# A change to a kernel

A Trainium2 kernel in raw Bass. Each change is traced through the code before it is run; then its result is given, and at the end why.

## The inputs

From the reference program:

~~~python
D_MODEL = 1024
BATCH = 1
SEQ = 128
DEPTH = 2
DEC_BATCH = 1
DEC_SEQ = 512
PAST_LEN = 128
GRID_W = 64
ROPE_BASE = 10000.0
EPS = 1e-6
Q_BLOCK = 128
H_M = 4
DK_M = 64
DV_M = 128
MLSTM_CHUNK = 64
F_BIAS = 3.0
H_A = 8
Q_RANK = 384
KV_RANK = 256
NOPE_A = 64
ROPE_A = 32
V_A = 64
H_D = 4
DK_D = 64
DV_D = 128
D_FF = 4 * D_MODEL
IN_SPLITS = (H_M * DK_M, H_M * DK_M, H_M * DV_M, H_M * DV_M, 4 * H_M,
             Q_RANK, KV_RANK, ROPE_A,
             H_D * 2 * DK_D, H_D * 2 * DK_D, H_D * DV_D,
             3 * D_MODEL)
IN_COLS = (2 * H_M * DK_M + 2 * H_M * DV_M + 4 * H_M + Q_RANK + KV_RANK + ROPE_A
           + 4 * H_D * DK_D + H_D * DV_D + 3 * D_MODEL)
kernel_name = "hybrid_mlstm_mla_diffattn_dit_step"
~~~

The reference program's inputs, by name, type and shape:

~~~text
x_prompt: float32 [1, 128, 1024]
x_sample: float32 [1, 512, 1024]
c: float32 [1, 1024]
cache_mla_ckv: float32 [1, 2, 128, 256]
cache_mla_krope: float32 [1, 2, 128, 32]
cache_diff_k: float32 [1, 2, 128, 4, 128]
cache_diff_v: float32 [1, 2, 128, 4, 128]
state_mlstm_C: float32 [1, 2, 2, 4, 64, 128]
state_mlstm_n: float32 [1, 2, 2, 4, 64]
state_mlstm_m: float32 [1, 2, 2, 4]
c_ctx: float32 [1024]
w_mod: float32 [2, 1024, 6144]
b_mod: float32 [2, 6144]
norm1_g: float32 [2, 1024]
w_in: float32 [2, 1024, 6832]
mlstm_gate_b: float32 [2, 16]
mlstm_norm_g: float32 [2, 512]
mla_q_norm_g: float32 [2, 384]
mla_w_q_up: float32 [2, 384, 768]
mla_kv_norm_g: float32 [2, 256]
mla_w_kv_up: float32 [2, 256, 1024]
diff_lambda: float32 [2, 4, 64]
diff_norm_g: float32 [2, 512]
w_br_mlstm: float32 [2, 512, 1024]
w_br_mla: float32 [2, 512, 1024]
w_br_diff: float32 [2, 512, 1024]
w_out: float32 [2, 1024, 1024]
norm2_g: float32 [2, 1024]
w_ff1: float32 [2, 1024, 4096]
w_ff2: float32 [2, 4096, 1024]
final_norm_g: float32 [1024]
~~~

## The kernel

This version passes the check below. Parts that the changes do not touch are left out, as marked.

~~~python
import math
from contextlib import ExitStack
import numpy as np
import concourse.bass as bass
from concourse import mybir
D = 1024
CTX, LAT, PAST = 128, 512, 128
DEPTH = 2
T = CTX + LAT
TK = T + PAST
HALF = T // 2
P = 128
KD = D // P
H_M, DK_M, DV_M = 4, 64, 128
H_A, NOPE, ROPE, V_A = 8, 64, 32, 64
Q_RANK, KV_RANK = 384, 256
KQ, KKV = Q_RANK // P, KV_RANK // P
H_D, DK_D, DV_D = 4, 64, 128
D_FF = 4 * D
EPS = 1e-6
GRID_W = 64
ROPE_BASE = 10000.0
# ... lines 23 to 29 stand in the diff
FIRST_BLOCK, DENSE = {}, 0
for _name, _n in STAGES:
    FIRST_BLOCK[_name] = DENSE
    DENSE += _n
BLOCKS = MOD_BLOCKS + DENSE
# ... lines 35 to 43 stand in the diff
              ("ma", H_A * 5), ("merge_a", 16),
              ("dv", 2), ("dq", 4), ("dk", 4), ("da", H_D * 10), ("merge_d", 16),
              ("wout", 8), ("norm2", 1), ("ff", 64)]
FIRST_USE, USES = {}, 0
for _name, _n in USE_STAGES:
    FIRST_USE[_name] = USES
    USES += _n
# ... lines 51 to 53 left out
for _name, _n in SPLIT_STAGES:
# ... lines 55 to 57 left out
FIRST_SQ, SQUARES = {}, 0
for _name, _n in SQ_STAGES:
    FIRST_SQ[_name] = SQUARES
    SQUARES += _n
FIRST_SQ_USED, SQ_USED = {}, 0
for _name, _n in SQ_STAGES:
# ... lines 64 to 69 left out
    at, out = 0, {}
# ... lines 71 to 73 left out
    return out, at
SMALL, SMALL_W = _columns([("bmod", 48), ("n1", 8), ("n2", 8), ("ng_m", 4), ("ng_q", KQ), ("ng_kv", KKV),
                           ("ng_d", 4), ("gb", 2), ("m0row", 1), ("m0", UNITS), ("lam", 256), ("lam_init", 2),
# ... lines 77 to 83 stand in the diff
    d, h = divmod(u, H_M)
    return d, h, 64 * (h % 2), h // 2, 32 * d + h
def trunk(nc, xT, condT, consts, small_d, past_d, w_d, yT, o_ckv, o_kr, o_dk, o_dv, o_C, o_n, o_m):
# ... lines 87 to 89 left out
    with ctx:
        base = [(nc.sbuf_base + 63) // 64 * 64]
        def at(name, shape, offset, dt=f32):
            return nc.alloc_sbuf_tensor_at(name, shape, dt, offset=offset)
        def sb(name, shape, dt=f32):
            off = base[0]
            base[0] += (int(np.prod(shape[1:])) * 4 + 63) // 64 * 64
            return at(name, shape, off, dt)
        def sem(name):
            return ctx.enter_context(nc.semaphore(name))
        x = sb("x", [P, KD, T])
        act_hi, act_lo = sb("act_hi", [P, KD, T], f32r), sb("act_lo", [P, KD, T], f32r)
        raw = sb("raw", [P, RAW, BLK])
        w_hi, w_lo = sb("w_hi", [P, SPLIT, BLK], f32r), sb("w_lo", [P, SPLIT, BLK], f32r)
        y_at = base[0]
        y = sb("y", [P, KD, T])
# ... lines 106 to 115 stand in the diff
        stage = sb("stage", [P, 2, T])
        A0 = base[0]
        qm, km = at("qm", [P, 2, T], A0), at("km", [P, 2, T], A0 + 5120)
# ... lines 119 to 130 left out
        acq = at("acq", [P, KQ, T], A0 + 35840)
# ... lines 132 to 143 left out
        two = ctx.enter_context(nc.psum_tensor("two", [P, 2, 512], f32))
        last_two = ctx.enter_context(nc.psum_tensor("last_two", [P, 2, 512], f32))
        one = [last_two[:, b, :] for b in range(2)]
        def c_(name, rows_=slice(0, P)):
            return cst[rows_, CONST[name][0]:CONST[name][1]]
# ... lines 149 to 155 stand in the diff
        C0 = s_("C0").rearrange("p (a e) -> p a e", e=DV_M)
        g_half, g_diff, neg_lam = cols[:, 0:4], cols[:, 4:8], cols[:, 8:9]
        lam_tmp = cols[:, 9:12]
        neg_max, row_sum = cols[:, 12:16], cols[:, 16:20]
        raw_loaded = [sem(f"raw_loaded{i}") for i in range(RAW)]
        mod_block_used = sem("mod_block_used")
        split_ready, block_used = sem("split_ready"), sem("block_used")
        ready, free = [sem("ready_a"), sem("ready_b")], [sem("free_a"), sem("free_b")]
# ... lines 164 to 169 stand in the diff
        sq_ready, sq_used = sem("sq_ready"), sem("sq_used")
        rs_ready, rs_used = sem("rs_ready"), sem("rs_used")
        whole, hi_done, lo_done = sem("whole"), sem("hi_done"), sem("lo_done")
        src_ready = sem("src_ready")
        vm_ready, qk_ready, mo_ready = sem("vm_ready"), sem("qk_ready"), sem("mo_ready")
        gate_rows, soft_rows, rows_ready, expm_ready = sem("gate_rows"), sem("soft_rows"), sem("rows_ready"), sem("expm_ready")
        colsT_ready, colsT_copied = sem("colsT_ready"), sem("colsT_copied")
        bc_ready, bc_copied, w_inter_ready, qw_ready = sem("bc_ready"), sem("bc_copied"), sem("w_inter_ready"), sem("qw_ready")
        arg_ready, e_ready, a_ready, a_used = sem("arg_ready"), sem("e_ready"), sem("a_ready"), sem("a_used")
        num_ready, num_copied = sem("num_ready"), sem("num_copied")
        kw_ready, state_ready, state_copied = sem("kw_ready"), sem("state_ready"), sem("state_copied")
        rden_ready = sem("rden_ready")
        gate_ready, y_done = sem("gate_ready"), sem("y_done")
        past_loaded = sem("past_loaded")
        raw_kept, roped = sem("raw_kept"), sem("roped")
        kv_norm_done, k_rope_done, kn_copied = sem("kv_norm_done"), sem("k_rope_done"), sem("kn_copied")
        qnope_copied, v_copied = sem("qnope_copied"), sem("v_copied")
        maxed, exped, p_ready = sem("maxed"), sem("exped"), sem("p_ready")
        pT_ready, pT_copied, o_ready, o_copied = sem("pT_ready"), sem("pT_copied"), sem("o_ready"), sem("o_copied")
        relu_ready, relu_used = sem("relu_ready"), sem("relu_used")
        x_updated, y_final = sem("x_updated"), sem("y_final")
# ... lines 191 to 195 left out
        def wait_free(pe, l, i, more=0):
            pe.wait_ge(free[i % 2], l * (USES // 2) + more + i // 2 + 1)
        def wait_ready(e, l, i, more=0):
            e.wait_ge(ready[i % 2], l * (USES // 2) + more + i // 2 + 1)
# ... lines 200 to 206 left out
        LATE = 4
# ... lines 208 to 211 left out
        block = ctx.enter_context(nc.Block())
        @block.sync
        def _(sp):
# ... lines 215 to 237 stand in the diff
        @block.gpsimd
# ... lines 239 to 261 stand in the diff
            def block_start(l, b, more=0):
                pe.wait_ge(split_ready, l * DENSE + more + (b + 1 + RAW))
            def project(l, first_use, first_block, tiles, nk, hi, lo, n=HALF, arrived=None, more_b=0, more_u=0):
                for p in range(tiles * nk):
                    m, k = divmod(p, nk)
                    b, q = divmod(p, 8)
                    slot, col = (first_block + b) % SPLIT, P * q
                    if q == 0:
                        block_start(l, first_block + b, more_b)
                    t, _, _ = buf(first_use + m)
# ... lines 272 to 275 left out
                    for h in range(2):
# ... lines 277 to 280 left out
                        if q == 0 and h == 0:
                            first.then_inc(block_used, 1)
                        mm(ps, wh, al, start=False, stop=False)
                        last = mm(ps, wl, ah, start=False, stop=k == nk - 1)
                    if k == nk - 1:
                        last.then_inc(ready[(first_use + m) % 2], 1)
            def project_tokens(l, first_use, first_block, arrived=None):
# ... lines 288 to 290 left out
                for b in range(4):
                    block_start(l, first_block + b)
                    slot = (first_block + b) % SPLIT
                    if arrived is not None:
                        pe.wait_ge(lo_done, arrived(2 * b + 1))
                    for t in range(5):
                        for kk in range(2):
                            k = 2 * b + kk
# ... lines 299 to 305 stand in the diff
                        if b == 3 and t in (1, 4):
                            last.then_inc(ready[t // 4], 1)
            def sums(l, use, first_sq, n, per_layer=SQUARES, off=0):
                wait_free(pe, l, use, off)
                for k in range(n):
                    sum_step(l, use, first_sq, n, k)
            def sum_step(l, use, first_sq, n, k):
                t, b, _ = buf(use)
                pe.wait_ge(sq_ready, l * SQUARES + first_sq + k + 1)
                for h in range(2):
                    last = mm(t[:, h, 0:HALF], ones, sq[:, k % 2, h * HALF:(h + 1) * HALF],
                              start=k == 0, stop=k == n - 1)
                last.then_inc(ready[b] if k == n - 1 else sq_used, 1)
            def head_sums(l, name, heads):
                for h in heads:
                    n = HEAD_NORMS[name] + h
                    pe.wait_ge(sq_ready, l * SQUARES + FIRST_SQ[name] + h + 1)
                    if h >= 2:
                        pe.wait_ge(head_sum_free, l * 8 + n - 1)
                    for a in range(2):
# ... lines 326 to 338 stand in the diff
                    for g in range(2):
                        if head_norm and p == 0:
                            head_sums(l, head_norm, (2 * g, 2 * g + 1))
                        project(l, u + g, b + g, 1, KD, act_hi, act_lo)
                    project(l, u + 2, b + 2, 2, 4, o_hi, o_lo,
                            arrived=(lambda k: l * SPLITS + FIRST_SPLIT[split_name] + k + 1) if p == 0 else None)
            def attend(l, name, maps, unit0, head0, q_of, k_of, v_of, heads, prob, probT):
                units = [(h, t) for h in range(heads) for t in range(5)]
                def scores(i):
# ... lines 348 to 350 left out
                    for m in range(maps):
                        use = FIRST_USE[name] + maps * i + m
                        wait_free(pe, l, use)
                        ps, b, _ = buf(use)
                        n = (k1 - k0) // (1 if t == LATE else 2)
                        for c in range((k1 - k0) // n):
                            last = mm(ps[:, c, 0:n], q_of(h, m)[:, q0:q1], k_of(h, m)[:, k0 + c * n:k0 + c * n + n],
                                      start=True, stop=True)
                        last.then_inc(ready[b], 1)
                def turn(i):
# ... lines 361 to 364 left out
                    src = prob[:, maps * (i % 2), :]
                    for c in range(1 if t == LATE else 5):
                        out = two[:, 0, P * c:P * c + P] if c < 4 else two[:, 1, 0:P]
                        last = nc.tensor.transpose(out, src[:, P * c:P * c + P], ident)
                    last.then_inc(pT_ready, 1)
                def values(i):
# ... lines 371 to 375 left out
                    if t == LATE:
                        last = mm(one[1][0:m, 0:CTX], v_of(h, 0), probT[:, i % 2, 0, :], start=True, stop=True)
                    else:
                        for c in range(5):
                            last = mm(one[0][0:m, P * t:P * t + P], v_of(h, c + 1), probT[:, i % 2, c, :],
                                      start=c == 0, stop=c == 4)
                    last.then_inc(o_ready, 1)
# ... lines 383 to 390 left out
            pe.wait_ge(cst_loaded, 32)
            pe.wait_ge(started, 1)
# ... lines 393 to 412 stand in the diff
                    mm(two[:, 1, ROWS * t:ROWS * t + ROWS], rows[0][:, P * t:P * t + P], ident[0:ROWS, 0:ROWS],
                       start=True, stop=True)
                for j in range(2):
                    last = mm(two[:, 0, P * j:P * j + P], km[:, j, 0:CTX], ident, start=True, stop=True)
                last.then_inc(colsT_ready, 1)
                def broadcast(u):
                    if u == 0:
# ... lines 420 to 426 stand in the diff
                def span(u, j):
                    if j == LATE:
                        return 0, CTX
                    return (CTX + P * j, T) if u < H_M else (CTX, CTX + P * (j + 1))
                def m_scores(i):
                    u, j = divmod(i, 5)
                    _, h, par, pair, _ = unit(u)
                    s0, _ = queries(j)
# ... lines 435 to 437 left out
                    t, b, _ = buf(use)
                    mm(t[:, 0, 0:q1 - q0], km[par:par + 64, pair, s0:s0 + P], qm[par:par + 64, pair, q0:q1],
                       start=True, stop=True).then_inc(ready[b], 1)
                def m_values(i):
                    u, j = divmod(i, 5)
                    d, h, par, pair, row = unit(u)
                    if j == 0:
                        pe.wait_ge(qw_ready, l * UNITS + u + 1)
                        if u:
                            pe.wait_ge(num_copied, l * UNITS + u)
# ... lines 448 to 458 left out
                    else:
                        mm(one[0][:, q0 - CTX:q1 - CTX], v, A, start=False, stop=j == 3)
                        mm(big[0][0:ROWS, 1, q0 - CTX:q1 - CTX], den_sel[:, u, :], A, start=False,
                           stop=u == UNITS - 1 and j == 3).then_inc(a_used, 1)
                broadcast(0)
                m_scores(0)
# ... lines 465 to 472 stand in the diff
                pe.wait_ge(mod_kept, l + 1)
                for u in range(UNITS):
                    _, h, _, _, _ = unit(u)
                    mm(two[0:DK_M, u // 4, P * (u % 4):P * (u % 4) + P], kw[:, u, :], vm[:, 0, P * h:P * h + P],
                       start=True, stop=True)
                    last = mm(one[1][0:DK_M, u:u + 1], kw[:, u, :], ones[:, 0:1], start=True, stop=True)
                last.then_inc(state_ready, 1)
# ... lines 480 to 482 left out
                for j in range(UNITS):
# ... lines 484 to 486 left out
                    t, b, _ = buf(use)
                    for h in range(2):
                        last = mm(t[:, h, 0:HALF], row_sel[:, u, :], rows[2][:, h * HALF:(h + 1) * HALF],
                                  start=True, stop=True)
                    last.then_inc(ready[b], 1)
# ... lines 492 to 503 left out
                for i in range(3):
# ... lines 505 to 507 left out
                    for tt in range(2):
                        t = 2 * i + tt
                        for kk in range(KKV):
# ... lines 511 to 516 left out
                            last = mm(ps[:, tt, :], ah, wl, start=False, stop=kk == KKV - 1)
# ... lines 518 to 543 left out
                            more_b=c * 16, more_u=c * 8)
            pe.wait_ge(layer_open, DEPTH + 1)
            sums(DEPTH, 0, 0, KD)
# ... lines 547 to 554 stand in the diff
                        act.wait_ge(sq_used, l * SQ_USED + FIRST_SQ_USED[first_sq] + k - 1)
                    f(sq[:, k % 2, :], ap, ACT.Square).then_inc(sq_ready, 1)
            def inverse_root(l, use, norm, n):
                t, b, _ = buf(use)
                act.wait_ge(rs_used, l * N_NORMS + norm + 1)
                wait_ready(act, l, use)
                f(two_parts(rs[:, :]), halves(t), ACT.Ln, bias=eps, scale=1.0 / n).then_inc(free[b], 1)
                act.drain()
                f(rs[:, :], rs[:, :], ACT.Exp, scale=-0.5).then_inc(rs_ready, 1)
            def head_norms(l, name, tiles, hi, rounded, split_name):
                def square(h):
                    act.wait_ge(src_ready, l * 16 + HEAD_NORMS[name] + h + 1)
                    f(sq[:, h % 2, :], tiles[:, h, :], ACT.Square).then_inc(sq_ready, 1)
                square(0)
                square(1)
                for h in range(4):
                    act.wait_ge(rs_used, l * N_NORMS + NORMS[name] + h + 1)
# ... lines 572 to 584 left out
            def merge(l, name, first_gate):
                for m in range(8):
                    use = FIRST_USE[name] + 4 * (m // 2) + m % 2
                    wait_ready(act, l, use)
                    act.wait_ge(y_done, l * 24 + first_gate + m + 1)
                    t, b, _ = buf(use)
                    f(two_parts(stage[:, m % 2, :]), halves(t), ACT.Tanh, scale=0.5).then_inc(free[b], 1)
                    act.drain().then_inc(gate_ready, 1)
            def attend(l, name, maps, unit0, heads, prob, probT, exp0):
                units = [(h, t) for h in range(heads) for t in range(5)]
                def exps(i):
# ... lines 596 to 598 left out
                    for m in range(maps):
                        use = FIRST_USE[name] + maps * i + m
                        ps, b, _ = buf(use)
# ... lines 602 to 604 left out
                        if t == LATE:
                            out, src = dst[:, 0:CTX], ps[:, 0, 0:CTX]
                        else:
                            out, src = two_parts(dst), halves(ps)
                        f(out, src, ACT.Exp, bias=neg_max[:, col:col + 1],
                          accum_out=row_sum[:, col:col + 1]).then_inc(free[b], 1)
                        act.drain().then_inc(exped, 1)
                def copyT(i):
# ... lines 613 to 617 left out
                    f(probT[:, i % 2, :, :].rearrange("p c q -> p (c q)")[:, 0:n],
                      two[:, :, :].rearrange("p a c -> p (a c)")[:, 0:n], ACT.Copy).then_inc(pT_copied, 1)
# ... lines 620 to 622 left out
                        exps(i + 1)
                    if i >= 1:
                        copyT(i - 1)
# ... lines 626 to 632 stand in the diff
                act.wait_ge(layer_open, l + 1)
# ... lines 634 to 640 stand in the diff
                wait_ready(act, l, FIRST_USE["mv"] + 1)
                f(vm[:, 0:2, :], big[0][:, :, :], ACT.Copy).then_inc(free[0], 1)
                f(vm[:, 2:4, :], big[1][:, :, :], ACT.Copy).then_inc(free[1], 1)
                f(vm[:, 4, :], two[:, 0, :], ACT.Copy).then_inc(vm_ready, 1)
# ... lines 645 to 649 left out
                f(rows[5][:, :], rows[5][:, :], ACT.Ln, bias=ones[0:ROWS, 0:1]).then_inc(soft_rows, 1)
                for name, n, dst, s in (("mq", 2, qm, DK_M ** -0.5), ("mk", 2, km, 1.0)):
                    for m in range(n):
                        wait_ready(act, l, FIRST_USE[name] + m)
                        t, b, _ = buf(FIRST_USE[name] + m)
                        f(two_parts(dst[:, m, :]), halves(t), ACT.Copy, scale=s).then_inc(free[b], 1)
                act.drain().then_inc(qk_ready, 1)
                for m in range(4):
# ... lines 658 to 663 stand in the diff
                act.dma_start(o_m[l, H_M:UNITS, :], rows[1][32:32 + H_M, 0:1]).then_inc(state_stored, 16)
                act.wait_ge(colsT_ready, l + 1)
                f(acol[:, :, :], two[:, 1, 0:5 * ROWS].rearrange("p (t r) -> p t r", r=ROWS), ACT.Copy)
                f(ktok[:, :], two[:, 0, 0:256], ACT.Copy)
                act.drain().then_inc(colsT_copied, 1)
                def unit_start(u):
                    _, h, par, pair, _ = unit(u)
                    act.wait_ge(bc_ready, l * UNITS + u + 1)
# ... lines 672 to 675 left out
                    act.drain().then_inc(bc_copied, 1)
                    if u:
                        act.wait_ge(num_ready, l * UNITS + u)
                    f(qw[par:par + 64, :], nMbc[par:par + 64, CTX:T], ACT.Exp, bias=s_("m0")[par:par + 64, u:u + 1])\
                        .then_inc(w_inter_ready, 1)
                def unit_end(u):
                    act.wait_ge(num_ready, l * UNITS + u + 1)
                    f(num_sb[:, u, CTX:T], one[0][:, :], ACT.Copy)
                    f(num_sb[:, u, 0:CTX], one[1][:, 0:CTX], ACT.Copy).then_inc(num_copied, 1)
                for i in range(40):
                    u, j = divmod(i, 5)
                    if j == 0:
# ... lines 688 to 693 stand in the diff
                unit_end(UNITS - 1)
                act.wait_ge(state_ready, l + 1)
                f(c_new[:, 0:4, :], two[0:DK_M, 0, :].rearrange("p (u e) -> p u e", e=DV_M), ACT.Copy)
                f(c_new[:, 4:8, :], two[0:DK_M, 1, :].rearrange("p (u e) -> p u e", e=DV_M), ACT.Copy)
                f(n_new[:, :], one[1][0:DK_M, 0:UNITS], ACT.Copy).then_inc(state_copied, 1)
# ... lines 699 to 701 left out
                for k in range(KQ):
                    wait_ready(act, l, FIRST_USE["acq"] + k)
                    t, b, _ = buf(FIRST_USE["acq"] + k)
                    f(two_parts(acq[:, k, :]), halves(t), ACT.Copy).then_inc(free[b], 1)
# ... lines 706 to 708 left out
                act.wait_ge(y_done, l * 24 + 8 + 2)
# ... lines 710 to 715 left out
                for k in range(KKV):
                    wait_ready(act, l, FIRST_USE["ckv"] + k)
                    t, b, _ = buf(FIRST_USE["ckv"] + k)
# ... lines 719 to 816 left out
        def _(dve):
# ... lines 818 to 821 left out
            def merge(l, name, first_gate, first):
                for m in range(8):
                    gate, use = first_gate + m, FIRST_USE[name] + 4 * (m // 2) + 2 + m % 2
                    dve.wait_ge(gate_ready, l * 24 + gate + 1)
                    wait_ready(dve, l, use)
                    t, b, _ = buf(use)
                    dst = y[:, m, :] if first else t1[:, :]
                    v.scalar_tensor_tensor(two_parts(dst), two_parts(stage[:, m % 2, :]), 1.0, halves(t), ALU.add,
                                           ALU.mult).then_inc(free[b], 1)
                    dve.drain()
                    if first:
                        dve.drain().then_inc(y_done, 1)
                    else:
                        v.tensor_tensor(y[:, m, :], y[:, m, :], t1[:, :], ALU.add).then_inc(y_done, 1)
                        dve.drain()
            def attend(l, name, maps, unit0, head0, heads, prob, exp0, out_of):
# ... lines 838 to 873 left out
                for i in range(-1, n + 3):
                    if i + 1 < n:
                        maxes(i + 1)
                    if 0 <= i < n:
                        normalise(i)
# ... lines 879 to 893 stand in the diff
            with dve.Fori(0, DEPTH) as l:
                dve.wait_ge(small_loaded, l * 16 + 16)
# ... lines 896 to 899 left out
                v.tensor_reduce(lam_tmp[:, 0:2], t2[:, 0:128].rearrange("p (a d) -> p a d", d=64), AX.X, ALU.add)\
# ... lines 901 to 907 left out
                def keep_mod(a, z, src, scale, j, g):
                    v.tensor_tensor(mod[:, a:z, :], src.rearrange("p (j g) -> p j g", g=2),
                                           s_("bmod")[:, a:z].unsqueeze(2).to_broadcast([P, z - a, 2]), ALU.add)
                    dve.drain()
                    v.scalar_tensor_tensor(scale[:, :, :], mod[:, 8 * j:8 * j + 8, :], 1.0,
                                           s_(g).unsqueeze(2).to_broadcast([P, KD, 2]), ALU.add, ALU.mult)
                    dve.drain()
                dve.wait_ge(rs_ready, l * N_NORMS + NORMS["norm1"] + 1)
# ... lines 916 to 923 stand in the diff
                            last = v.tensor_scalar(stage[:, k % 2, a:b], y[:, k, a:b], scale1[:, k, g:g + 1],
                                                   mod[:, k, g:g + 1], ALU.mult, ALU.add)
                        last.then_inc(whole, 1)
# ... lines 927 to 931 left out
                t, b, _ = buf(use)
                v.tensor_scalar(two_parts(rows[0][:, :]), halves(t)[0:ROWS], s_("gb")[0:ROWS, 0:1], None, ALU.add)
                v.tensor_scalar(two_parts(rows[1][:, :]), halves(t)[64:64 + ROWS], s_("gb")[64:64 + ROWS, 1:2], None,
                                ALU.add).then_inc(free[b], 1)
# ... lines 936 to 985 left out
                def product(i):
                    u, j = divmod(i, 5)
                    _, h, _, _, _ = unit(u)
                    use = FIRST_USE["ms"] + i
                    t, b, _ = buf(use)
# ... lines 991 to 993 left out
                    if i >= 2:
                        pu, pj = divmod(i - 2, 5)
                        if pj == LATE:
                            dve.wait_ge(num_ready, l * UNITS + pu + 1)
                        else:
                            dve.wait_ge(a_used, l * (4 * UNITS) + 4 * pu + pj + 1)
                    v.tensor_tensor(abuf[:, i % 2, 0:n], ebuf[:, i % 2, 0:n], t[:, 0, 0:n], ALU.mult)\
                        .then_inc(free[b], 1)
# ... lines 1002 to 1004 left out
                                        ebuf[:, i % 2, last_col:last_col + 1], None, ALU.mult).then_inc(kw_ready, 1)
                    dve.drain().then_inc(a_ready, 1)
# ... lines 1007 to 1014 stand in the diff
                        product(i)
                    else:
# ... lines 1017 to 1019 left out
                dve.wait_ge(num_ready, l * UNITS + UNITS)
# ... lines 1021 to 1030 left out
                dve.wait_ge(num_copied, l * UNITS + UNITS)
                for h in range(H_M):
                    for d in range(2):
                        u, use = h + H_M * d, FIRST_USE["mr"] + 2 * h + d
                        wait_ready(dve, l, use)
                        t, b, _ = buf(use)
# ... lines 1037 to 1182 left out
def _tiles(w, k0=None):
    kk, n = w.shape
    return w.reshape(kk // P, P, n // P, P).transpose(2, 1, 0, 3)
def _wide(w):
    kk, n = w.shape
    return w.reshape(kk // 256, 2, P, n // 512, 512).transpose(3, 0, 2, 1, 4).reshape(-1, P, BLK)
def _pairs(tiles):
    m, _, k, _ = tiles.shape
    s = tiles.transpose(0, 2, 1, 3).reshape(m * k // 8, 8, P, P)
    return s.transpose(0, 2, 1, 3).reshape(-1, P, BLK)
# ... lines 1193 to 1195 left out
def _blocks(i, l):
    w = i["w_in"][l]
    cut = np.cumsum([256, 256, 512, 512, 16, 384, 256, 32, 512, 512, 512])
    mq, mk, mv, mo, mg, acq, ckv, kr, dq, dk, dv, gates = np.split(w, cut, axis=1)
    mgp = np.zeros((D, P), w.dtype)
# ... lines 1201 to 1204 left out
    qu = i["mla_w_q_up"][l].reshape(Q_RANK, H_A, NOPE + ROPE)
    qn, qr = qu[:, :, :NOPE].reshape(Q_RANK, -1), qu[:, :, NOPE:].reshape(Q_RANK, -1)
    qs = _swap(qr, ROPE)
    qall = np.concatenate([qn, qr[:, :P], qs[:, :P], qr[:, P:], qs[:, P:]], axis=1)
    ku = i["mla_w_kv_up"][l].reshape(KV_RANK, H_A, NOPE + V_A)
    kn, kv = ku[:, :, :NOPE].reshape(KV_RANK, -1), ku[:, :, NOPE:].reshape(KV_RANK, -1)
    def merge(g, br):
# ... lines 1212 to 1226 stand in the diff
    s = np.zeros((P, SMALL_W), np.float32)
    def put(name, a, r=slice(0, P)):
        s[r, SMALL[name][0]:SMALL[name][1]] = a
    for name, key in (("bmod", "b_mod"), ("n1", "norm1_g"), ("n2", "norm2_g"), ("ng_m", "mlstm_norm_g"),
                      ("ng_q", "mla_q_norm_g"), ("ng_kv", "mla_kv_norm_g"), ("ng_d", "diff_norm_g")):
        put(name, _columns_of(i[key][l]))
# ... lines 1233 to 1246 left out
        d, h, par, pair, row = unit(u)
# ... lines 1248 to 1261 left out
def _constants():
    s = np.zeros((P, CONST_W), np.float32)
    def put(name, a, r=slice(0, P)):
        s[r, CONST[name][0]:CONST[name][1]] = a
    t = np.arange(LAT)
    row, col = (t // GRID_W).astype(np.float32), (t % GRID_W).astype(np.float32)
    for name, dim in (("d", DK_D), ("a", ROPE)):
# ... lines 1269 to 1272 left out
        put("cos_" + name, np.tile(np.concatenate([c, c]), (P // dim, 1)))
        sign = [z, -z] if name == "d" else [-z, z]
        put("sin_" + name, np.tile(np.concatenate(sign), (P // dim, 1)))
    p, q = np.arange(P)[:, None], np.arange(P)[None, :]
    put("mask_f", np.where(q >= p, 0.0, NEG))
    put("mask_b", np.where(q <= p, 0.0, NEG))
    put("ident", np.eye(P))
    put("ones", 1.0)
    den, rsel = np.zeros((P, UNITS, ROWS)), np.zeros((P, UNITS, P))
    for u in range(UNITS):
        den[:, u, unit(u)[4]] = 1.0
# ... lines 1284 to 1289 stand in the diff
    import concourse.bacc as bacc
    from concourse.bass_utils import run_bass_kernel_spmd as run
    i = {k: np.asarray(v) for k, v in inputs.items()}
    f32 = mybir.dt.float32
# ... lines 1294 to 1300 stand in the diff
        "in_w": np.stack([_blocks(i, l) for l in range(DEPTH)]),
    }
    outs = {"out_y": (P, KD, T), "out_ckv": (DEPTH, P, KKV, CTX), "out_kr": (DEPTH, ROPE, CTX),
            "out_dk": (DEPTH, P, 4, CTX), "out_dv": (DEPTH, CTX, 512), "out_C": (DEPTH, DK_M, UNITS, DV_M),
            "out_n": (DEPTH, DK_M, UNITS), "out_m": (DEPTH, UNITS, 1)}
# ... lines 1306 to 1319 left out
~~~

## The check

Each version is built for the chip and then run in the instruction-level simulator with its race detector on. The run must end, and the outputs must be finite and agree with the reference within bounds. A version can fail by a data race, a semaphore race, a deadlock, NaN or inf, wrong values, a read of memory that it has not written, or a refusal by the build. The simulator fills memory that was never written with NaN and refuses most reads of bytes that still belong to an earlier tile.

## Change 1, to the kernel above

~~~diff
--- before.py
+++ after.py
@@ -23,7 +23,8 @@
 UNITS = 2 * H_M
 ROWS = 32 + H_M
 BLK = 1024
-MOD_BLOCKS = 6 * D // P
+MOD_BLOCKS = 6 * D * KD // BLK
+MOD_CHUNKS = 6 * D // 512
 FF_CHUNKS = 4
 STAGES = [("mv", 4), ("mg", 1), ("mq", 2), ("mk", 2), ("mo", 4), ("acq", 3), ("merge_m", 12), ("ckv", 2), ("qup", 3), ("kr", 1), ("kvn", 1), ("kvv", 1), ("merge_a", 12),
           ("dv", 4), ("dq", 4), ("dk", 4), ("merge_d", 12), ("wout", 8), ("ff", 64)]
@@ -35,9 +36,15 @@
 RAW, SPLIT = 4, 2
 assert BLOCKS % RAW == 0 and DENSE % SPLIT == 0
 MOD_A, DENSE_A = 16, FIRST_BLOCK["acq"]
-RUNS = [("mod", MOD_A), ("dense", DENSE_A), ("mod", MOD_BLOCKS - MOD_A), ("dense", DENSE - DENSE_A)]
-BEFORE = [0, 0, MOD_A, DENSE_A]
-RUN_START = [0, MOD_A, MOD_A + DENSE_A, MOD_BLOCKS + DENSE_A]
+RUNS = [("mod", MOD_A - 4), ("dense", SPLIT), ("mod", 4), ("dense", DENSE_A - SPLIT),
+        ("mod", MOD_BLOCKS - MOD_A), ("dense", DENSE - DENSE_A)]
+PLACES = {"mod": [], "dense": []}
+ORDER = []
+for _kind, _n in RUNS:
+    for _ in range(_n):
+        PLACES[_kind].append(len(ORDER))
+        ORDER.append((_kind, len(PLACES[_kind]) - 1))
+assert len(ORDER) == BLOCKS
 USE_STAGES = [("norm1", 1), ("mv", 2), ("mg", 1), ("mq", 2), ("mk", 2), ("mo", 4),
               ("ms", UNITS * 5), ("acq", KQ), ("mr", UNITS), ("merge_m", 16),
               ("qn", 1), ("ckv", KKV), ("kn", 1), ("qup", 8), ("kr", 1), ("kvn", 4), ("kvv", 3),
@@ -77,7 +84,7 @@
                            ("fin", 8), ("n0", 4 * ROWS), ("C0", 4 * DV_M)])
 CONST, CONST_W = _columns([("cos_d", LAT), ("sin_d", LAT), ("cos_a", LAT), ("sin_a", LAT), ("mask_f", P),
                            ("mask_b", P), ("ident", P), ("ones", P), ("den_sel", UNITS * ROWS),
-                           ("row_sel", UNITS * P), ("eps", 1)])
+                           ("row_sel", UNITS * P), ("fold_sel", 4), ("eps", 1)])
 PAST_C, PAST_W = _columns([("ckv", KKV * PAST), ("kr", PAST), ("dk", 4 * PAST), ("dv", H_D * DV_D)])
 NEG = -1e30
 def unit(u):
@@ -106,10 +113,11 @@
         num_sb = at("num_sb", [P, UNITS, T], y_at)
         cst = sb("cst", [P, CONST_W])
         small = sb("small", [P, SMALL_W])
-        cond = sb("cond", [P, KD, 2])
+        cond = sb("cond", [P, KD, 32])
         mod = sb("mod", [P, 48, 2])
         scale1, scale2 = sb("scale1", [P, KD, 2]), sb("scale2", [P, KD, 2])
         cols = sb("cols", [P, 32])
+        mod_row = sb("mod_row", [P, 2, 256])
         rs = sb("rs", [P, T])
         sq = sb("sq", [P, 2, T])
         t1, t2 = sb("t1", [P, T]), sq[:, 1, :]
@@ -149,7 +157,7 @@
         def s_(name, rows_=slice(0, P)):
             return small[rows_, SMALL[name][0]:SMALL[name][1]]
         ones, ident = c_("ones"), c_("ident")
-        eps = c_("eps")
+        eps, fold_sel = c_("eps"), c_("fold_sel")
         den_sel = c_("den_sel").rearrange("p (u r) -> p u r", r=ROWS)
         row_sel = c_("row_sel", slice(0, ROWS)).rearrange("p (u c) -> p u c", c=P)
         n0 = s_("n0").rearrange("p (a r) -> p a r", r=ROWS)
@@ -164,6 +172,7 @@
         x_loaded, cst_loaded, small_loaded = sem("x_loaded"), sem("cst_loaded"), sem("small_loaded")
         layer_open, started = sem("layer_open"), sem("started")
         cond_done = sem("cond_done")
+        row_ready, row_copied, row_free = sem("row_ready"), sem("row_copied"), sem("row_free")
         silu_done, mod_kept = sem("silu_done"), sem("mod_kept")
         den_read = sem("den_read")
         head_sum, head_sum_free = sem("head_sum"), sem("head_sum_free")
@@ -215,23 +224,28 @@
             sp.dma_start(x[:, :, :], xT).then_inc(x_loaded, 16)
             sp.wait_ge(started, 1)
             with sp.Fori(0, DEPTH) as l:
-                for r, (kind, n) in enumerate(RUNS):
-                    def load(i, j, count, of_kind, before):
+                place = 0
+                for kind, n in RUNS:
+                    def load(place, i):
+                        of_kind, index = ORDER[place - RAW]
+                        index -= DENSE if place < RAW else 0
                         if of_kind == "mod":
-                            sp.wait_ge(mod_block_used, l * MOD_BLOCKS + count + before)
+                            sp.wait_ge(mod_block_used, l * MOD_BLOCKS + i + (index + 1))
                         else:
-                            sp.wait_ge(split_ready, l * DENSE + count + (before + RAW))
-                        slot = (RUN_START[r] + j) % RAW
-                        sp.dma_start(raw[:, slot, :], w_d[l, i + (RUN_START[r] + j)]).then_inc(raw_loaded[slot], 16)
-                    last_kind, last_n = RUNS[r - 1]
-                    before = BEFORE[r - 1] + last_n - RAW - (DENSE if r == 0 else 0)
-                    for j in range(RAW):
-                        load(0, j, j + 1, last_kind, before)
-                    with sp.Fori(0, n // RAW - 1) as i:
-                        for j in range(RAW):
-                            load(i * RAW + RAW, j, i * RAW, kind, BEFORE[r] + j + 1)
-                    for j in range(n % RAW):
-                        load(n // RAW * RAW, j, n // RAW * RAW - RAW, kind, BEFORE[r] + j + 1)
+                            sp.wait_ge(split_ready, l * DENSE + i + (index + 1 + RAW))
+                        slot = place % RAW
+                        sp.dma_start(raw[:, slot, :], w_d[l, i + place]).then_inc(raw_loaded[slot], 16)
+                    head = min(n, RAW)
+                    for j in range(head):
+                        load(place + j, 0)
+                    if n >= 2 * RAW:
+                        with sp.Fori(0, n // RAW - 1) as i:
+                            for j in range(RAW):
+                                load(place + RAW + j, i * RAW)
+                        head = n // RAW * RAW
+                    for j in range(head, n):
+                        load(place + j, 0)
+                    place += n
             sp.wait_ge(y_final, KD)
             sp.dma_start(yT, x[:, :, :]).then_inc(stored, 16)
             sp.wait_ge(stored, 16)
@@ -239,23 +253,26 @@
         def _(pool):
             pool.wait_ge(cst_loaded, 32)
             with pool.Fori(0, DEPTH) as l:
-                for r in (1, 3):
-                    def split(i, j, more):
-                        place, dense = RUN_START[r] + more + j, BEFORE[r] + more + j
-                        slot, to = place % RAW, dense % SPLIT
-                        pool.wait_ge(raw_loaded[slot], l * (16 * BLOCKS // RAW) + i * 16 + 16 * (place // RAW + 1))
-                        pool.wait_ge(block_used, l * DENSE + i * RAW + (dense + 1))
-                        nc.gpsimd.tensor_tensor(w_hi[:, to, :], raw[:, slot, :],
-                                                ones[:, 0:1].to_broadcast([P, BLK]), ALU.mult)
-                        pool.drain()
-                        nc.gpsimd.tensor_tensor(w_lo[:, to, :], raw[:, slot, :], w_hi[:, to, :].bitcast(f32),
-                                                ALU.subtract).then_inc(split_ready, 1)
-                    n = RUNS[r][1]
-                    with pool.Fori(0, n // RAW) as i:
-                        for j in range(RAW):
-                            split(i, j, 0)
-                    for j in range(n % RAW):
-                        split(0, j, n // RAW * RAW)
+                def split(block, i):
+                    place, to = PLACES["dense"][block], block % SPLIT
+                    slot = place % RAW
+                    pool.wait_ge(raw_loaded[slot], l * (16 * BLOCKS // RAW) + i * 16 + 16 * (place // RAW + 1))
+                    pool.wait_ge(block_used, l * DENSE + i * RAW + (block + 1))
+                    nc.gpsimd.tensor_tensor(w_hi[:, to, :], raw[:, slot, :],
+                                            ones[:, 0:1].to_broadcast([P, BLK]), ALU.mult)
+                    pool.drain()
+                    nc.gpsimd.tensor_tensor(w_lo[:, to, :], raw[:, slot, :], w_hi[:, to, :].bitcast(f32),
+                                            ALU.subtract).then_inc(split_ready, 1)
+                block = 0
+                for n in [n for kind, n in RUNS if kind == "dense"]:
+                    looped = n // RAW * RAW
+                    if looped:
+                        with pool.Fori(0, n // RAW) as i:
+                            for j in range(RAW):
+                                split(block + j, i)
+                    for j in range(looped, n):
+                        split(block + j, 0)
+                    block += n
         @block.tensor
         def _(pe):
             mm = nc.tensor.matmul
@@ -299,7 +316,7 @@
                             wh, wl = w_hi[:, slot, 512 * kk:512 * kk + 512], w_lo[:, slot, 512 * kk:512 * kk + 512]
                             ah, al = act_hi[:, k, P * t:P * t + P], act_lo[:, k, P * t:P * t + P]
                             first = mm(outs[t], ah, wh, start=k == 0, stop=False)
-                            if t == 0 and kk == 0:
+                            if t == 0 and kk == 0 and first_block + b:
                                 first.then_inc(block_used, 1)
                             mm(outs[t], al, wh, start=False, stop=False)
                             last = mm(outs[t], ah, wl, start=False, stop=k == KD - 1)
@@ -326,13 +343,28 @@
                         last = mm((two, last_two)[h % 2][:, a, 0:HALF], ones, sq[:, h % 2, a * HALF:(a + 1) * HALF],
                                   start=True, stop=True)
                     last.then_inc(head_sum, 1)
-            def mod_tile(l, r, j, i, out):
-                place = RUN_START[r] + j
-                slot = place % RAW
-                pe.wait_ge(raw_loaded[slot], l * (16 * BLOCKS // RAW) + i * 16 + 16 * (place // RAW + 1))
-                for k in range(KD):
-                    last = mm(out, raw[:, slot, P * k:P * k + P], cond[:, k, :], start=k == 0, stop=k == KD - 1)
-                last.then_inc(mod_block_used, 1)
+            def mod_rows(l, c, out):
+                for q in range(4):
+                    place = PLACES["mod"][4 * c + q]
+                    pe.wait_ge(raw_loaded[place % RAW], l * (16 * BLOCKS // RAW) + 16 * (place // RAW + 1))
+                    for kk in range(2):
+                        for half in range(2):
+                            r = 32 * (2 * half + kk)
+                            a = 512 * kk + 256 * half
+                            last = mm(out[r:r + 32, :], cond[:, 2 * q + kk, :], raw[:, place % RAW, a:a + 256],
+                                      start=q == 0, stop=q == 3)
+                            if c + q + kk + half == 0:
+                                last.then_inc(block_used, 1)
+                    last.then_inc(row_ready if q == 3 else mod_block_used, 1)
+            def mod_fold(l, c, out):
+                pe.wait_ge(row_copied, l * MOD_CHUNKS + c + 1)
+                for j in range(4):
+                    half = j // 2
+                    last = mm(out[:, 2 * j:2 * j + 2], mod_row[:, c % 2, P * (j % 2):P * (j % 2) + P],
+                              fold_sel[:, 2 * half:2 * half + 2], start=True, stop=True)
+                    if j == 0:
+                        last.then_inc(mod_block_used, 1)
+                last.then_inc(row_free, 1)
             def merge(l, name, o_hi, o_lo, split_name, head_norm=None):
                 for p in range(4):
                     u, b = FIRST_USE[name] + 4 * p, FIRST_BLOCK[name] + 3 * p
@@ -393,20 +425,21 @@
             with pe.Fori(0, DEPTH) as l:
                 pe.wait_ge(silu_done, 1)
                 wait_free(pe, l, FIRST_USE["norm1"])
-                for m in range(MOD_A):
-                    mod_tile(l, 0, m, 0, one[0][:, 2 * m:2 * m + 2])
-                    if m % 2:
-                        sum_step(l, FIRST_USE["norm1"], FIRST_SQ["norm1"], KD, m // 2)
+                for c in range(MOD_A // 4 + 1):
+                    if c < MOD_A // 4:
+                        mod_rows(l, c, two[:, c % 2, 0:256])
+                    if c:
+                        mod_fold(l, c - 1, one[0][:, 8 * c - 8:8 * c])
+                        for k in (2 * c - 2, 2 * c - 1):
+                            sum_step(l, FIRST_USE["norm1"], FIRST_SQ["norm1"], KD, k)
                 def h_arrived(k):
                     return l * SPLITS + FIRST_SPLIT["h1"] + k + 1
                 project_tokens(l, FIRST_USE["mv"], FIRST_BLOCK["mv"], h_arrived)
                 for name, n in (("mg", 1), ("mq", 2), ("mk", 2), ("mo", 4)):
                     project(l, FIRST_USE[name], FIRST_BLOCK[name], n, KD, act_hi, act_lo)
-                def mod_tiles(i):
-                    for m in range(4 * i, 4 * i + 4):
-                        mod_tile(l, 2, m, 0, two[:, 1, 256 + 2 * m:258 + 2 * m])
-                mod_tiles(0)
                 pe.wait_ge(vm_ready, l + 1)
+                mod_rows(l, 4, two[:, 0, 0:256])
+                mod_fold(l, 4, one[1][:, 256:264])
                 pe.wait_ge(qk_ready, l + 1)
                 pe.wait_ge(rows_ready, l + 1)
                 for t in range(5):
@@ -420,7 +453,6 @@
                         pe.wait_ge(colsT_copied, l + 1)
                     else:
                         pe.wait_ge(bc_copied, l * UNITS + u)
-                        mod_tiles(u)
                     mm(two[:, 0, :], row_sel[:, u, :], rows[4][:, CTX:T], start=True, stop=True)
                     mm(two[:, 1, 0:CTX], row_sel[:, u, :], rows[4][:, 0:CTX], start=True, stop=True)\
                         .then_inc(bc_ready, 1)
@@ -465,8 +497,13 @@
                 for i in range(40):
                     if i + 1 < 40:
                         m_scores(i + 1)
-                    if i % 5 == 1 and i // 5 + 1 < UNITS:
-                        broadcast(i // 5 + 1)
+                    u = i // 5
+                    if i % 5 == 1 and u + 1 < UNITS:
+                        pe.wait_ge(bc_copied, l * UNITS + u + 1)
+                        mod_rows(l, 5 + u, two[:, 0, 0:256])
+                    if i % 5 == 3 and u + 1 < UNITS:
+                        mod_fold(l, 5 + u, one[1][:, 264 + 8 * u:272 + 8 * u])
+                        broadcast(u + 1)
                     m_values(i)
                 pe.wait_ge(kw_ready, l * UNITS + UNITS)
                 pe.wait_ge(num_copied, l * UNITS + UNITS)
@@ -547,8 +584,10 @@
         @block.scalar
         def _(act):
             f = nc.scalar.activation
-            def squares(l, first_sq, first_src, tiles, sources_wait=True):
+            def squares(l, first_sq, first_src, tiles, sources_wait=True, only=None):
                 for k, ap in enumerate(tiles):
+                    if only is not None and k not in only:
+                        continue
                     if sources_wait is not None:
                         act.wait_ge(src_ready, sources_wait(k))
                     if k >= 2:
@@ -626,7 +665,7 @@
             act.dma_start(cst[:, :], consts).then_inc(cst_loaded, 16)
             act.dma_start(cond[:, :, :], condT).then_inc(cst_loaded, 16)
             act.wait_ge(cst_loaded, 32)
-            f(mod[:, 0:KD, :], cond[:, :, :], ACT.Tanh, scale=0.5).then_inc(cond_done, 1)
+            f(t1[:, 0:32 * KD].rearrange("p (k g) -> p k g", g=32), cond[:, :, :], ACT.Tanh, scale=0.5).then_inc(cond_done, 1)
             act.wait_ge(x_loaded, 16)
             act.wait_ge(started, 1)
             with act.Fori(0, DEPTH) as l:
@@ -634,7 +673,13 @@
                 act.dma_start(small[:, :], small_d[l]).then_inc(small_loaded, 16)
                 act.wait_ge(lam_sums, l + 1)
                 f(lam_tmp[:, 0:2], lam_tmp[:, 0:2], ACT.Exp).then_inc(lam_exps, 1)
-                squares(l, FIRST_SQ["norm1"], 0, [x[:, k, :] for k in range(KD)], None)
+                def keep_row(c, src):
+                    act.wait_ge(row_ready, l * MOD_CHUNKS + c + 1)
+                    act.wait_ge(row_free, l * MOD_CHUNKS + c + 1)
+                    f(mod_row[:, c % 2, :], src, ACT.Copy).then_inc(row_copied, 1)
+                for c in range(MOD_A // 4):
+                    squares(l, FIRST_SQ["norm1"], 0, [x[:, k, :] for k in range(KD)], None, (2 * c, 2 * c + 1))
+                    keep_row(c, two[:, c % 2, 0:256])
                 inverse_root(l, FIRST_USE["norm1"], NORMS["norm1"], D)
                 round_tiles(l, "h1", [(act_hi[:, k, :], stage[:, k % 2, :]) for k in range(KD)])
                 wait_ready(act, l, FIRST_USE["mv"])
@@ -658,6 +703,7 @@
                     wait_ready(act, l, FIRST_USE["mo"] + m)
                     t, b, _ = buf(FIRST_USE["mo"] + m)
                     f(two_parts(mo_th[:, m, :]), halves(t), ACT.Tanh, scale=0.5).then_inc(free[b], 1)
+                keep_row(4, two[:, 0, 0:256])
                 act.wait_ge(rows_ready, l + 1)
                 f(rows[5][:, :], rows[1][:, :], ACT.Exp, scale=-1.0).then_inc(expm_ready, 1)
                 act.dma_start(o_m[l, 0:H_M, :], rows[1][0:H_M, CTX - 1:CTX]).then_inc(state_stored, 16)
@@ -688,6 +734,8 @@
                         if u:
                             unit_end(u - 1)
                         unit_start(u)
+                    if j == 2 and u + 1 < UNITS:
+                        keep_row(5 + u, two[:, 0, 0:256])
                     act.wait_ge(arg_ready, l * 40 + i + 1)
                     n = CTX if j == LATE else (LAT - P * j if u < H_M else P * (j + 1))
                     f(ebuf[:, i % 2, 0:n], ebuf[:, i % 2, 0:n], ACT.Exp).then_inc(e_ready, 1)
@@ -879,15 +927,16 @@
                     if i >= 3:
                         outputs(i - 3)
                 dve.drain()
-            for s, n in ((split_ready, RAW), (block_used, 1), (free[0], 1), (free[1], 1), (rs_used, 1), (y_done, 2), (relu_used, 2)):
+            for s, n in ((split_ready, RAW), (block_used, 1), (free[0], 1), (free[1], 1), (row_free, 2), (rs_used, 1), (y_done, 2), (relu_used, 2)):
                 v.memset(cols[:, 0:1], 0.0).then_inc(s, n)
                 dve.drain()
             v.memset(cols[:, 0:1], 0.0).then_inc(started, 1)
             dve.wait_ge(cst_loaded, 32)
             dve.wait_ge(cond_done, 1)
-            v.scalar_tensor_tensor(mod[:, 0:KD, :], mod[:, 0:KD, :], 1.0, cond[:, :, :], ALU.add, ALU.mult)
+            silu = t1[:, 0:32 * KD].rearrange("p (k g) -> p k g", g=32)
+            v.scalar_tensor_tensor(silu, silu, 1.0, cond[:, :, :], ALU.add, ALU.mult)
             dve.drain()
-            v.tensor_scalar(cond[:, :, :], mod[:, 0:KD, :], 0.5, None, ALU.mult).then_inc(silu_done, 1)
+            v.tensor_scalar(cond[:, :, :], silu, 0.5, None, ALU.mult).then_inc(silu_done, 1)
             dve.wait_ge(x_loaded, 16)
             dve.drain()
             v.memset(cols[:, 0:32], 0.0).then_inc(layer_open, 1)
@@ -916,8 +965,8 @@
                 for k in range(KD):
                     v.tensor_tensor(y[:, k, :], x[:, k, :], rs[:, :], ALU.mult)
                 dve.drain().then_inc(rs_used, 1)
-                dve.wait_ge(mod_block_used, l * MOD_BLOCKS + MOD_A)
-                keep_mod(0, MOD_A, one[0][:, 0:2 * MOD_A], scale1, 1, "n1")
+                dve.wait_ge(row_free, l * MOD_CHUNKS + 2 + MOD_A // 4)
+                keep_mod(0, 2 * KD, one[0][:, 0:4 * KD], scale1, 1, "n1")
                 for k in range(KD + 1):
                     if k < KD:
                         for g, a, b in GROUPS:
@@ -1007,8 +1056,8 @@
                 argument(0)
                 for i in range(40):
                     if i == 36:
-                        dve.wait_ge(mod_block_used, l * MOD_BLOCKS + MOD_BLOCKS)
-                        keep_mod(MOD_A, 48, two[:, 1, 256:320], scale2, 4, "n2")
+                        dve.wait_ge(row_free, l * MOD_CHUNKS + 2 + MOD_CHUNKS)
+                        keep_mod(2 * KD, 6 * KD, one[1][:, 256:256 + 8 * KD], scale2, 4, "n2")
                         dve.drain().then_inc(mod_kept, 1)
                     if i % 5 != 4 and i + 1 < 40:
                         argument(i + 1)
@@ -1212,15 +1261,15 @@
         gt, bt = _pairs(_tiles(gates[:, D * g:D * g + D])), _pairs(_tiles(br))
         return [b for p in range(4) for b in (gt[2 * p], gt[2 * p + 1], bt[p])]
     f1, f2 = _pairs(_tiles(i["w_ff1"][l])), i["w_ff2"][l]
-    w_mod = _pairs(_tiles(i["w_mod"][l]))
-    out = [w_mod[:MOD_A], _wide(mv)] + [_pairs(_tiles(a)) for a in (mgp, mq, mk, mo)]
-    out += [w_mod[MOD_A:], _pairs(_tiles(acq)), merge(0, i["w_br_mlstm"][l])]
+    out = [_wide(mv)] + [_pairs(_tiles(a)) for a in (mgp, mq, mk, mo, acq)] + [merge(0, i["w_br_mlstm"][l])]
     out += [_pairs(_tiles(a)) for a in (ckv, qall, krp, kn)] + [_wide(kv)]
     out += [merge(1, i["w_br_mla"][l]), _wide(dv), _pairs(_tiles(dq)), _pairs(_tiles(dk))]
     out += [merge(2, i["w_br_diff"][l]), _pairs(_tiles(i["w_out"][l]))]
     for c in range(FF_CHUNKS):
         out += [f1[8 * c:8 * c + 8], _pairs(_tiles(f2[D * c:D * c + D]))]
-    return np.concatenate([np.stack(o) if isinstance(o, list) else o for o in out])
+    kinds = {"mod": _wide(i["w_mod"][l]),
+             "dense": np.concatenate([np.stack(o) if isinstance(o, list) else o for o in out])}
+    return np.stack([kinds[kind][index] for kind, index in ORDER])
 def _columns_of(a):
     return a.reshape(-1, P).T
 def _small(i, l):
@@ -1284,6 +1333,7 @@
         rsel[unit(u)[4], u, :] = 1.0
     put("den_sel", den.reshape(P, -1))
     put("row_sel", rsel.reshape(P, -1))
+    put("fold_sel", np.concatenate([(p % 32 == np.arange(2)) & (p // 64 == half) for half in range(2)], axis=1))
     put("eps", EPS)
     return s
 def kernel(**inputs):
@@ -1294,7 +1344,8 @@
     tokens = np.concatenate([i["x_prompt"][0], i["x_sample"][0]])
     arrays = {
         "in_x": np.ascontiguousarray(tokens.reshape(T, KD, P).transpose(2, 1, 0)),
-        "in_cond": np.ascontiguousarray(np.stack([i["c_ctx"], i["c"][0]]).reshape(2, KD, P).transpose(2, 1, 0)),
+        "in_cond": np.ascontiguousarray(np.pad(np.stack([i["c_ctx"], i["c"][0]]), ((0, 30), (0, 0)))
+                                        .reshape(32, KD, P).transpose(2, 1, 0)),
         "in_const": _constants(),
         "in_small": np.stack([_small(i, l) for l in range(DEPTH)]),
         "in_past": np.stack([_past(i, l) for l in range(DEPTH)]),
~~~

### Trace

1. Hunks in order.
   - MOD_BLOCKS is still 48, and MOD_CHUNKS = 12 is new.
   - RUNS becomes mod 12, dense 2, mod 4, dense 11, mod 32, dense 131, with tables ORDER and PLACES.
   - CONST gains fold_sel (4 columns).
   - cond widens to [P,8,32], and mod_row [P,2,256] is new.
   - New semaphores: row_ready, row_copied, row_free.
   - The SP loader and pool splitter are rewritten over raw and w_hi/w_lo.
   - project_tokens drops the block_used increment of block 0.
   - mod_tile becomes mod_rows (banks of `two`) and mod_fold (banks of `one`).
   - The PE norm1 loop, the step before the mLSTM, broadcast and the 40-step loop change.
   - ACT squares gains `only`; keep_row is added; silu moves to t1.
   - DVE initial counts and both keep_mod waits and sources change.
   - Host packing, fold_sel and condT change.

2. Places. DENSE sums to 144, DENSE_A = 13, BLOCKS = 192. Mod 0-11 sit at 0-11, dense 0-1 at 12-13, mod 12-15 at 14-17, dense 2-12 at 18-28, mod 16-47 at 29-60, dense 13-143 at 61-191. The runs sum to 192, so the assert holds.

3. Loader.
   - Places 0-3 use ORDER[-4..-1], dense 140-143 less 144. The waits are split_ready >= 144l+1..4, met in layer 0 by the initial 4.
   - n=12: head 0-3, then Fori(0,2) covers 4-11.
   - n=11: head 18-21, one loop trip 22-25, tail 26-28 waiting on dense 6-8.
   - n=131: head 4, 31 trips, tail 189-191.
   - Each loop trip moves four places, so slot and kind stay fixed. Every place is loaded once.

4. Does mod_block_used let SP overwrite a raw slot early? Block q=3 of a chunk is counted only by `mod_fold`, and for c = 0, 1, 2 mod_rows(c+1) runs before mod_fold(c). Block 4's last matmul brings the count to 4, when blocks 0-4 are all read. The count therefore lags the reads, and the Trainium skill states that matmuls complete in program order. The overwrite cannot come early.

5. Does the lag deadlock? Place 7 needs 4, reached at block 4. Place 10 needs 7, reached by fold(0), and place 11 needs 8, reached by block 8. After fold(1) the count is 11, which releases place 14. Place 15 needs 12, reached by mod_rows(3) q=0. Places 16 and 17 need split_ready 5 and 6.
   Split 1 needs block_used 2: one initial, one from `if c + q + kk + half == 0`. Both splits can run before mod_rows(3) q=2, so the chain moves. In layer 1, split 1 needs 146 = 1+144+1. Its slot was last read by block 143, ahead of that matmul on PE.

6. Pool: dense 2 is place 18, slot 2, waiting 16*(4+1)=80; slot 2 loads are 2, 6, 10, 14, 18. That matches. block_used 3 comes from project_tokens b=1, meaning block 0 is finished. The dropped increment is replaced exactly once.

7. Arithmetic of the rows. `_wide` makes block 4c+q hold rows 256q..256q+255 with kk outer. Outputs go to partitions 0, 64, 32, 96 as (kk,half) = (0,0), (0,1), (1,0), (1,1), each summing its k over q.
   - Do four open groups in one bank clear each other? Each owns one 32-partition quadrant. The Trainium skill on PSUM says first_mm clears bank × written quadrant, so they are independent.
   - Column tile starts 0/32/64/96 are legal starts by its TensorE page.
   - fold_sel picks p%32==g and p//64==half, adding both kk quadrants. Column 8c+2j+g equals 2(4c+j)+g, which is what keep_mod reads.

8. NaN risk: mod_row spans 128 partitions. All four quadrants are written, and the 30 padded cond columns are zero, with silu zero. t1 is written by Tanh over 256 columns before DVE reads it after cond_done; cond arrives by the widened DMA. fold_sel is inside cst and is filled by `put`.

9. Norm1 ordering. ACT does squares 0,1 then keep_row(0); PE does rows(0), rows(1), fold(0) after row_copied 1, then sums 0,1. Square 2 waits sq_used 1, given by sum 0, whose inputs are ready. Trip c=4 folds chunk 3 and sums 6,7. No cycle.
   Bank reuse: rows(2) rewrites two bank 0 after fold(0), which waited on ACT's copy. project_tokens writes bank 0 after fold(3). mod_row slots: c=2 waits row_free 3, which is 2+fold(0).

10. Layer wrap: rows(0) writes bank 0 of `two`. Its printed late writer is the merge_d head sums. The later head 3 sum used last_two, and PE then waits on splits derived from those norms. Whether ff touches `two` lies in lines left out.

11. Chunk 4: PE waits vm_ready before rows(4) into two bank 0, so ACT has read it. keep_row(4) follows the mo tanh, and all four mo projections are already issued on PE. fold(4) then permits the column transposes to overwrite `two`. Places 29-32 need splits 9-12, already required by the projections.

12. Main loop, u=0: at i=1 PE waits bc_copied 1, then runs rows(5); ACT runs keep_row(5) at i=2; at i=3 fold(5) waits row_copied, then broadcast(1). PE reaches i=1 after m_values(0), so ACT has already passed unit_start(0); nothing waits backward. For u=6 the fold is chunk 11, at 312:320; total 12 chunks. ACT's unit 7 bc_ready comes from i=33, in time.

13. Is one[1] a bank conflict? unit_end reads one[1][:,0:128] on ACT while folds write 256:320 in the same bank. fold(5+u) waits row_copied from keep_row at j==2, and unit_end(u-1) stands earlier in ACT's FIFO, at j==0. The next LATE write is on PE itself. That closes.
    At i==36 DVE reads one[1]: row_free 14 orders all folds. Before it, product(35) consumes ACT's exponential 35, issued behind unit_end(6). The e_ready wait inside product is in left-out lines. PE's LATE write at 39 needs product(39), after keep_mod, and the state matmuls wait mod_kept. Clearing written-bits by a later start leaves data intact, so fold columns survive.

14. Accumulations in one[0] and big[0] cross the new matmuls, which go to two bank 0 and one[1], other banks. row_free starts at 2 and then rises only from PE, and row_copied only from ACT. Host order of `out` matches STAGES, and `kinds[kind][index]` matches ORDER.

15. SBUF grows by 960+2048 bytes. The total cannot be formed from the printed lines.

16. Forecast: no fault found. The riskiest new access is the fold into one[1] beside ACT's unit_end read; it is closed by `pe.wait_ge(row_copied, l * MOD_CHUNKS + c + 1)`. Residual doubt lies in space and in the 32-row outputs at partition 96.

Verdict before the run: it passes the check (chance of passing: 80 in 100).

### Result

The version passed the check.

## Why change 1 passed

A near version failed with a data race:

~~~text
PsumBankConflict: PSUM bank conflict (core 0): PE WRITE(last_two) and the earlier PE WRITE(last_two) both use PSUM bank 6, partitions 0-31, and nothing orders them: the earlier instruction is PE instruction #34 and engine PE is only synchronized with PE instructions through #20. PSUM collision: two Tensor Engine matmuls from different row tiles (stationary operands at SBUF partitions 0 and 64, tiling mode 64x128) write the same PSUM bank quadrant (partitions 0-127 and 0-127) without ordering. The PE array runs different row tiles of one tiling mode concurrently; on trn2 this is NRT error 1004 (PSUM_COLLISION) at 4 or more fp32 columns per matmul and silently wrong sums at 1-2 columns.
[cut]
~~~

From that version to this one (the hunks that bear on the fault; one other is left out):

~~~diff
--- before.py
+++ after.py
@@ -85,5 +85,5 @@
 CONST, CONST_W = _columns([("cos_d", LAT), ("sin_d", LAT), ("cos_a", LAT), ("sin_a", LAT), ("mask_f", P),
                            ("mask_b", P), ("ident", P), ("ones", P), ("den_sel", UNITS * ROWS),
-                           ("row_sel", UNITS * P), ("fold_sel", 2), ("eps", 1)])
+                           ("row_sel", UNITS * P), ("fold_sel", 4), ("eps", 1)])
 PAST_C, PAST_W = _columns([("ckv", KKV * PAST), ("kr", PAST), ("dk", 4 * PAST), ("dv", H_D * DV_D)])
 NEG = -1e30
@@ -354,11 +354,13 @@
                             last = mm(out[r:r + 32, :], cond[:, 2 * q + kk, :], raw[:, place % RAW, a:a + 256],
                                       start=q == 0, stop=q == 3)
+                            if c + q + kk + half == 0:
+                                last.then_inc(block_used, 1)
                     last.then_inc(row_ready if q == 3 else mod_block_used, 1)
             def mod_fold(l, c, out):
                 pe.wait_ge(row_copied, l * MOD_CHUNKS + c + 1)
                 for j in range(4):
-                    r = slice(64 * (j // 2), 64 * (j // 2) + 64)
-                    last = mm(out[:, 2 * j:2 * j + 2], mod_row[r, c % 2, P * (j % 2):P * (j % 2) + P], fold_sel[r, :],
-                              start=True, stop=True)
+                    half = j // 2
+                    last = mm(out[:, 2 * j:2 * j + 2], mod_row[:, c % 2, P * (j % 2):P * (j % 2) + P],
+                              fold_sel[:, 2 * half:2 * half + 2], start=True, stop=True)
                     if j == 0:
                         last.then_inc(mod_block_used, 1)
@@ -1332,5 +1334,5 @@
     put("den_sel", den.reshape(P, -1))
     put("row_sel", rsel.reshape(P, -1))
-    put("fold_sel", (np.arange(P)[:, None] % 32 == np.arange(2)[None, :]))
+    put("fold_sel", np.concatenate([(p % 32 == np.arange(2)) & (p // 64 == half) for half in range(2)], axis=1))
     put("eps", EPS)
     return s
~~~

The riskiest place is the fold on TensorE. Four matmuls per chunk write adjacent columns of one PSUM bank, in `one[0]` for the first chunks and `one[1]` later. Each must take only the two quadrants of `mod_row` that hold its half.

In this version every fold reads all 128 partitions: `mod_row[:, c % 2, P * (j % 2):P * (j % 2) + P]` against `fold_sel[:, 2 * half:2 * half + 2]`. The half is chosen by zeros, through `(p % 32 == np.arange(2)) & (p // 64 == half)`. All four matmuls of a fold therefore use the whole row range, and none of them runs in a different row tile from the others.

The near version chose the half by partitions, `r = slice(64 * (j // 2), 64 * (j // 2) + 64)`. Its stationary operands started at SBUF partitions 0 and 64. The message names this: two matmuls "from different row tiles" writing `last_two`, bank 6, with nothing ordering them. The likely pair is j=1 and j=2 of one fold.

The rule comes from the message and from the Trainium skill's PSUM page: different row tiles may not access one bank at the same time. Full-height operands give the right sums only because the selector's entries for the other half are exactly zero and all four quadrants of `mod_row` are written and finite; the padded `cond` columns let the 32-row outputs fill every quadrant.

The two versions also differ in the `block_used` lines, which this message does not test.

On a chip. No chip run of this version is shown, and a pass in the simulator leaves that open.

The trace in hindsight. The forecast was right, but the row-tile hazard that decides the near version was never tested. Steps 7 and 8 come nearest: the `fold_sel` zeros and the finite quadrants of `mod_row`. Step 16 names ACT's `unit_end` read as the riskiest access; the near version's run shows a greater one, fold against fold in one bank. Step 13's bank question looked at ACT and DVE, and took PE's own writes as ordered by its queue without asking about row tiles.

Step 5's counts hold when recounted: mod_rows(0) and mod_rows(1) give 3+3, fold(0) makes it 7, and block 8 makes it 8.

Steps 10, 13 and 15 rested partly on left-out lines. The pass settles space and the partition-96 outputs; the layer wrap it settles for the simulator only.

To carry over. When matmuls of one accumulation bank are split by operand partitions, check the start partition of each stationary operand: different row tiles of one tiling mode writing one bank quadrant without ordering collide, while full-height operands with zeros in the selector do not.
